# A change to a kernel

A Trainium2 kernel in raw Bass. Each change is traced through the code before it is run; then its result is given, and at the end why.

## The inputs

From the reference program:

~~~python
D_MODEL = 1024
BATCH = 1
SEQ = 1024
DEPTH = 1
DEC_BATCH = 1
DEC_SEQ = 512
PAST_LEN = 128
D_MIX = D_MODEL
HEAD_DIM = 64
CONV_W = 3 * D_MIX // 8
FOURIER_W = D_MIX // 4
SGU_W = D_MIX - CONV_W - FOURIER_W
CONV_HEADS = CONV_W // HEAD_DIM
FOURIER_GROUPS = FOURIER_W // HEAD_DIM
SGU_HEADS = SGU_W // HEAD_DIM
CONV_K = 3
CHUNK = 128
IN_W = 3 * CONV_W + FOURIER_W + 2 * SGU_W
SPLITS = (CONV_W, 2 * CONV_W, 3 * CONV_W, 3 * CONV_W + FOURIER_W, 3 * CONV_W + FOURIER_W + SGU_W)
N_EXPERTS = 16
CAPACITY_FACTOR = 2
D_EXPERT = D_MODEL
N_MOD = 6
EPS = 1e-6
kernel_name = 'hybrid_parallel_conv_fourier_sgu_ec_moe_encoder'
_drawn_inputs = setup_inputs
def setup_inputs(seed: int = 0) -> dict:
    key = jax.random.key(seed)
    ks = jax.random.split(key, 24)
    nrm = jax.random.normal
    f32 = jnp.float32
    return {
        'x_prompt': nrm(ks[0], (BATCH, SEQ, D_MODEL), f32),
        'x_sample': nrm(ks[1], (DEC_BATCH, DEC_SEQ, D_MODEL), f32),
        'c_prompt': nrm(ks[2], (BATCH, D_MODEL), f32),
        'c_sample': nrm(ks[3], (DEC_BATCH, D_MODEL), f32),
        'w_ada': nrm(ks[4], (DEPTH, D_MODEL, N_MOD * D_MODEL), f32) * (0.5 * D_MODEL ** -0.5),
        'b_ada': nrm(ks[5], (DEPTH, N_MOD * D_MODEL), f32) * 0.02,
        'g_mix': 1.0 + 0.02 * nrm(ks[6], (DEPTH, D_MODEL), f32),
        'w_in': nrm(ks[7], (DEPTH, D_MODEL, IN_W), f32) * D_MODEL ** -0.5,
        'conv_w': nrm(ks[8], (DEPTH, CONV_K, CONV_W), f32) * CONV_K ** -0.5,
        'g_sgu': 1.0 + 0.02 * nrm(ks[9], (DEPTH, SGU_W), f32),
        'w_spatial': nrm(ks[10], (DEPTH, SGU_HEADS, CHUNK, CHUNK), f32) * CHUNK ** -0.5,
        'b_spatial': 1.0 + 0.02 * nrm(ks[11], (DEPTH, SGU_HEADS, CHUNK), f32),
        'g_grp': 1.0 + 0.02 * nrm(ks[12], (DEPTH, D_MIX), f32),
        'w_out': nrm(ks[13], (DEPTH, D_MIX, D_MODEL), f32) * D_MIX ** -0.5,
        'g_ffn': 1.0 + 0.02 * nrm(ks[14], (DEPTH, D_MODEL), f32),
        'w_router': nrm(ks[15], (DEPTH, D_MODEL, N_EXPERTS), f32) * D_MODEL ** -0.5,
        'w_gate': nrm(ks[16], (DEPTH, N_EXPERTS, D_MODEL, D_EXPERT), f32) * D_MODEL ** -0.5,
        'w_up': nrm(ks[17], (DEPTH, N_EXPERTS, D_MODEL, D_EXPERT), f32) * D_MODEL ** -0.5,
        'w_down': nrm(ks[18], (DEPTH, N_EXPERTS, D_EXPERT, D_MODEL), f32) * D_EXPERT ** -0.5,
        'g_final': 1.0 + 0.02 * nrm(ks[19], (D_MODEL,), f32),
    }
def setup_inputs(seed=0):
    import zlib
    import numpy as np
    out = dict(_drawn_inputs(seed))
    spreads = {}
    factors = {'g_mix': 5.952,
     'g_sgu': 8.0,
     'b_spatial': 8.0,
     'g_grp': 8.0,
     'g_ffn': 8.0,
     'g_final': 2.829}
    for name, (base, spread) in spreads.items():
        noise = np.random.default_rng([zlib.crc32(name.encode()), seed]).standard_normal(out[name].shape)
        drawn = base * np.exp(spread * noise) if base else spread * noise
        out[name] = __import__('jax').numpy.asarray(drawn.astype(out[name].dtype))
    for name, factor in factors.items():
        out[name] = (out[name] * factor).astype(out[name].dtype)
    return out
~~~

## The kernel

This version passes the check below. Parts that the changes do not touch are left out, as marked.

~~~python
import numpy as np
import concourse.bass as bass
from concourse import mybir
P = 128
D = 1024
KB = D // P
W = (1024, 512)
BASE = (0, W[0])
TOK = sum(W)
NT = TOK // P
GT = 4
GW = GT * P
NG = tuple(w // GW for w in W)
TL = tuple(w // P for w in W)
T0 = (0, TL[0])
CONV_W, FOUR_W, SGU_W = 384, 256, 384
HD = 64
# ... lines 18 to 21 left out
NE = 16
CAP_P, CAP_S = 2 * W[0] // NE, 2 * W[1] // NE
CAP = CAP_P + CAP_S
CAPS = (CAP_P, CAP_S)
AW = 256
N_MIX = 2 * D // GW
N_ADA = N_MIX + 4 * D // AW
RS, SR = 3, 4
CW = 256
N_CH = 12
RAW = 4
SPL = 6
FB = D // P
F32, F32R, U32 = mybir.dt.float32, mybir.dt.float32r, mybir.dt.uint32
ACT = mybir.ActivationFunctionType
# ... lines 37 to 42 stand in the diff
        out += [("zc", i), ("za", i), ("zb", i)]
    out += [("zv", 0), ("zv", 1), ("vt", 0), ("zv", 2), ("vt", 1), ("zf", 0), ("vt", 2), ("zf", 1), ("zu", 0),
            ("ab", 0), ("zu", 1), ("zu", 2)]
    if s:
        return out
    mixed = []
    for n, step in enumerate(out):
        mixed.append(step)
        blocks += step[0] in COL
        if ada < N_ADA and ada - N_MIX < blocks and out[min(n + 1, len(out) - 1)][0] != "vt":
            mixed.append(("ada", ada))
            ada += 1
    assert ada == N_ADA
    return mixed
def ada_cols(j):
    first = GW * j if j < N_MIX else 2 * D + AW * (j - N_MIX)
    return slice(first, first + width_of(j))
def width_of(j):
    return GW if j < N_MIX else AW
def weight_stream():
    out = []
    for s in range(2):
        for kind, i in z_steps(s):
            if kind == "ada":
                out += [("ada", i, q) for q in range(2)]
# ... lines 68 to 75 stand in the diff
def bank_jobs():
    who = {"zc": "act", "za": "dve", "zb": "dve", "zf": "act", "zu": "act", "zv": "act", "vt": "dve"}
    jobs = [(("vec",), "dve")]
    def x_blocks(s):
        return [(("hT", s, g, b), "act" if b % 2 == 0 else "dve") for g in range(NG[s]) for b in range(KB)]
    def router(s, g):
        r = []
        for b in range(KB):
# ... lines 84 to 86 left out
    for j in range(N_MIX):
        if j == N_MIX - 1:
            jobs += x[0:4]
        jobs += [(("ada", j), "dve_mod")] + ([(("mod", j - 1), "dve_mod")] if j else [])
    jobs += [(("mod", N_MIX - 1), "dve_mod")] + x[4:] + [(("wsp", 0), "dve"), (("wsp", 1), "dve")]
    for s in range(2):
        for kind, i in z_steps(s):
            if kind == "ada":
                jobs.append((("ada", i), "dve"))
            elif kind == "ab":
                jobs += [(("ab", s, t), "act" if t % 2 else "dve") for t in range(TL[s])]
            else:
                jobs += [((kind, s, i, g), who[kind]) for g in range(NG[s])]
        if s:
            jobs.append((("idx", 0), "dve"))
# ... lines 102 to 108 stand in the diff
                jobs += router(s, 0)
        jobs += router(s, NG[s] - 1) + [(("lt", s), "dve")]
        if s == 0:
            jobs += x_blocks(1)
        jobs += [(("aff", s, g), "dve") for g in range(NG[s])]
    return jobs + [(("idx", 1), "dve")]
def dft_constants():
    def seq(s):
        half = s // 2
        n = np.arange(s).reshape(s // 256, P, 2)
        n = n.transpose(2, 0, 1).reshape(s // P, P)
        ang = 2 * np.pi * ((n[:, :, None] * np.arange(half)) % s) / s
# ... lines 121 to 127 left out
    return {"dft_0": seq(W[0]), "dft_1": seq(W[1]), "dft_head": head.astype(np.float32),
            "ident": np.eye(P, dtype=np.float32)}
def encoder_kernel(nc, a, y_p, y_s):
    K = 1024
    base = (nc.sbuf_base + 63) // 64 * 64
    def at(name, offset, shape, dt=F32):
        return nc.alloc_sbuf_tensor_at(name, [P] + shape, dt, offset=base + int(offset))
    def pair(name, offsets, shape, dt=F32):
        return [at(f"{name}{s}", offsets[s] * K, shape(W[s]), dt) for s in range(2)]
    hT = pair("hT", (0, 0), lambda w: [2, KB, w], F32R)
    Yhl = pair("Yhl", (0, 0), lambda w: [KB, 2, w], F32R)
    Y = pair("Y", (64, 64), lambda w: [KB, w])
    wring = pair("wring", (96, 32), lambda w: [SR, 2, D], F32R)
    stages = [at("stage0", 84 * K, [2, GW]), at("stage1", 154 * K, [2, AW])]
    wo = at("wo", 96 * K, [KB, 2, D], F32R)
    xg = pair("xg", (128, 32), lambda w: [w // GW, GT, D])
    ht_a = pair("ht_a", (160, 64), lambda w: [2, GW])
    ht_d = pair("ht_d", (164, 68), lambda w: [2, GW])
    xjunk = pair("xjunk", (168, 80), lambda w: [D])
    zc_sb = pair("zc_sb", (128, 80), lambda w: [w])
    a_pad = pair("a_pad", (132, 82), lambda w: [w + 2])
    cv = pair("cv", (137, 85), lambda w: [w])
    zfT = pair("zfT", (142, 88), lambda w: [2, w])
    vF = pair("vF", (150, 92), lambda w: [2, GW])
    vjunk = pair("vjunk", (132, 82), lambda w: [SGU_W])
    brow = at("brow", 76 * K, [4, GW])
# ... lines 154 to 164 stand in the diff
    shf_b = at("shf_b", 168 * K, [D])
    gsf_b = at("gsf_b", 172 * K, [D])
    gffn_b = at("gffn_b", 176 * K, [D])
    h2T = at("h2T", 176 * K, [4, GW])
    xr = at("xr", 64 * K, [2, D])
    x2 = at("x2", 72 * K, [2, D])
    h2 = at("h2", 80 * K, [GT, D])
    lgT = at("lgT", 160 * K, [GW])
    L = at("L", 162 * K, [GT, 2, 32])
    L2 = at("L2", 163 * K, [GT, 2, NE])
    affm = at("affm", 163.5 * K, [TL[0], NE])
    aff = at("aff", 176 * K, [W[0]])
# ... lines 177 to 206 left out
    ones = small("ones", [1])
# ... lines 208 to 239 left out
    jobs = bank_jobs()
    index = {k: n for n, (k, _) in enumerate(jobs)}
    drainer = dict(jobs)
# ... lines 243 to 248 left out
    def wait_filled(eng, *key):
        eng.wait_ge(bank_filled, index[key] + 1)
    def wait_drained(eng, *key):
        eng.wait_ge(drained[drainer[key]], nth[key])
    def bank(*key):
        return ps[:, index[key] % 8, :]
# ... lines 255 to 269 left out
    def wait_used(eng, c):
        if c in ada_parts:
            eng.wait_ge(ada_part_used, ada_parts[c] + 1)
        elif c[0] == "ada":
            wait_filled(eng, "ada", c[1])
# ... lines 275 to 302 left out
    y_hi, y_lo, sq_done, sq_added, var_y, std_y, rsy_ready = sems(
# ... lines 304 to 306 left out
    lg_used, lgt_zero, exp_in, exp_out, aff_ready, topk_ready, routed = sems(
# ... lines 308 to 327 left out
    def load_chunk(eng, e, j):
        slot = raw[:, j % RAW, :]
        if j < 8:
            src = (w_g, w_u)[j % 2][e, :, :, CW * (j // 2):CW * (j // 2 + 1)]
            dst = slot.rearrange("p (k f) -> p k f", k=KB)
        else:
            src = w_d[e, :, 2 * (j - 8):2 * (j - 8) + 2, :]
            dst = slot.rearrange("p (k f) -> p k f", k=2)
        eng.dma_start(dst, src).then_inc(raw_in[j % RAW], 16)
    with nc.Block() as block:
        @block.sync
        def _(sp):
# ... lines 340 to 345 left out
            def load_stream(n):
                c = stream[n]
                if n >= RS:
                    before = stream[n - RS]
                    if before in dft_n:
                        sp.wait_ge(dft_used, dft_n[before] + 1)
                    elif before[0] == "dft":
                        wait_filled(sp, ("even", "odd")[2 * before[2] // TL[before[1]]], before[1], 1)
                    else:
                        sp.wait_ge(ws_lo, split_n[before] + 1)
                slot = wraw[:, n % RS, :]
                if c[0] == "ada":
                    _, j, q = c
# ... lines 359 to 369 left out
                sp.dma_start(slot, src).then_inc(ws_in[n % RS], 16)
# ... lines 371 to 373 left out
            def load_xr(tt):
                sp.dma_start(xr[:, tt % 2, :], x_rows(tt)).then_inc(xr_in[tt % 2], 16)
# ... lines 376 to 381 left out
            for n in range(2 * N_MIX):
                j, h = n // 2, n % 2
                src = w_ada[GW * h:GW * (h + 1), GW * j:GW * (j + 1)].rearrange("(k p) n -> p k n", p=P)
                sp.dma_start(ada_w[:, j, 4 * h:4 * h + 4, :], src).then_inc(ada_in[n], 16)
# ... lines 386 to 388 left out
            for s in range(2):
                stream_until(None if s else ("wi", 1, "zc", 0))
                wait_filled(sp, "ssq", s)
                sp.wait_ge(y_lo, KB * (s + 1))
                load_xr(T0[s])
                load_xr(T0[s] + 1)
                for col, dst, arrived in ((2 * D, gtm_b, gtm_in), (3 * D, shf_b, ffn_in), (4 * D, gsf_b, ffn_in)):
                    sp.dma_start(dst[:, :], mod_d[s:s + 1, col:col + D].to_broadcast([P, D])).then_inc(arrived, 16)
                sp.dma_start(gffn_b[:, :], a["g_ffn"].to_broadcast([P, D])).then_inc(ffn_in, 16)
# ... lines 398 to 401 left out
                else:
                    for s2 in range(2):
                        sp.dma_start(gtf_b[:, s2, :], mod_d[s2:s2 + 1, 5 * D:6 * D].to_broadcast([P, D])
                                     ).then_inc(gtf_in, 16)
                    for j in range(RAW):
                        load_chunk(sp, 0, j)
                for t in range(TL[s]):
                    tt = T0[s] + t
                    sp.wait_ge(h2_ready, tt + 1)
                    sp.dma_start(acc_d[P * tt:P * (tt + 1), :], x2[:, tt % 2, :]).then_inc(x2_out[tt % 2], 16)
                    sp.dma_start(h2_d[P * tt:P * (tt + 1), :], h2[:, tt % GT, :]).then_inc(h2_out[tt % GT], 16)
# ... lines 413 to 419 stand in the diff
                    sp.wait_ge(w_split, e * N_CH + (j + 1))
                    sp.sem_inc(sp_tick, 1)
                    if j < N_CH - RAW:
                        load_chunk(sp, e, j + RAW)
                    else:
                        load_chunk(sp, e + 1, j + RAW - N_CH)
            for j in range(N_CH - RAW):
                sp.wait_ge(w_split, (NE - 1) * N_CH + j + 1)
                load_chunk(sp, NE - 1, j + RAW)
            sp.dma_start(gfin_b[:, :], a["g_final"].rearrange("(a n) -> a n", a=1).to_broadcast([P, D])
                         ).then_inc(gfin_in, 16)
            sp.wait_ge(ye_free, NE + 1)
            for tt in range(NT):
                sp.dma_start(fin[:, tt, :], acc_d[P * tt:P * (tt + 1), :]).then_inc(fin_in[tt], 16)
            for tt in range(NT):
                sp.wait_ge(fin_ready, tt + 1)
                sp.dma_start(out_rows(tt), fin[:, tt, :]).then_inc(fin_out, 16)
            sp.wait_ge(fin_out, 16 * NT)
        @block.gpsimd
        def _(pool):
            pool.memset(ones[:, :], 1.0).then_inc(ones_set, 1)
# ... lines 441 to 450 left out
            for j in range(N_ADA):
                wait_drained(pool, "ada", j)
# ... lines 453 to 465 left out
            def scatter(e, copies):
# ... lines 467 to 471 left out
                pool.indirect_dma_start(acc_d, bass.IndirectOffsetOnAxis(ap=iscat[:, 0:1], axis=0), ye[:, 0, :],
                                        None, compute_op=ALU.add).then_inc(scattered, 16)
                pool.indirect_dma_start(acc_d, bass.IndirectOffsetOnAxis(ap=iscat[0:CAP_S, 1:2], axis=0),
                                        ye[0:CAP_S, 1, :], None, compute_op=ALU.add).then_inc(scattered, 16)
# ... lines 476 to 490 left out
        def _(act):
            n_step, n_split = [0], [0]
            def step(ins):
                ins.then_inc(act_step, 1)
                n_step[0] += 1
            def after_step():
                act.wait_ge(act_step, n_step[0])
            def drain(ins, *key):
                assert drainer[key] == "act"
                ins.then_inc(drained["act"], 1)
            def split_hi(c):
                n = raw_n[c]
                act.wait_ge(ws_in[n % RS], 16 * (n // RS + 1))
                if c[0] == "wo":
                    dst = wo[:, c[1], 0, :]
# ... lines 506 to 513 stand in the diff
                        wait_used(act, ring[ring_n[c] - SR])
                act.activation(dst, wraw[:, n % RS, :], ACT.Copy).then_inc(ws_hi, 1)
            def split_ahead(chunks):
                last = ring_n[chunks[-1]] + SR - 1
                end = len(ring) if ring_n[chunks[0]] >= first_s else first_s
                while n_split[0] <= min(last, end - 1):
                    split_hi(ring[n_split[0]])
                    n_split[0] += 1
# ... lines 522 to 529 left out
            act.activation(silw[:, :, 0:2], silc[:, :].rearrange("p (s k) -> p k s", s=2), ACT.Copy).then_inc(silw_hi, 1)
            def ada_drain(j):
                wait_filled(act, "ada", j)
                wait_drained(act, "ada", j - 1)
                act.activation(ada_lo[0:2, 0:AW], bank("ada", j)[32:34, 0:AW], ACT.Copy).then_inc(ada_lo_ready, 1)
            def x_stats(s, g):
                tt = T0[s] + GT * g
                act.wait_ge(x_in[2 * s + g], 16)
                if s:
                    for i in range(GT):
                        act.wait_ge(h2_out[i], 16 * TL[0] // GT)
# ... lines 541 to 547 left out
            def hT_drains(s, g):
# ... lines 549 to 551 left out
                for b in range(KB):
                    i = n_even + b // 2
                    if b % 2:
                        act.wait_ge(ht_mod, i + 1)
                        act.activation(hT[s][:, 0, b, cols], ht_d[s][:, (b // 2) % 2, :], ACT.Copy).then_inc(hT_hi, 1)
                    else:
# ... lines 558 to 564 left out
                        drain(act.activation(hT[s][:, 0, b, cols], tmp, ACT.Copy), "hT", s, g, b)
            def mixers(s):
                for kind, i in z_steps(s):
# ... lines 568 to 572 left out
                    for g in range(NG[s]):
                        cols = slice(GW * g, GW * (g + 1))
                        if kind == "zc":
# ... lines 576 to 578 left out
                            drain(act.activation(zc_sb[s][:, cols], bank("zc", s, i, g), ACT.Copy), "zc", s, i, g)
                        if kind == "zf":
                            wait_filled(act, "zf", s, i, g)
                            drain(act.activation(zfT[s][:, i, cols], bank("zf", s, i, g), ACT.Copy), "zf", s, i, g)
                        if kind == "zu":
                            wait_filled(act, "zu", s, i, g)
                            if s and not i and not g:
                                act.wait_ge(x2_out[0], 16 * TL[0] // 2)
                                act.wait_ge(x2_out[1], 16 * TL[0] // 2)
                            drain(act.activation(Y[s][:, 5 + i, cols], bank("zu", s, i, g), ACT.Gelu_apprx_tanh),
                                  "zu", s, i, g)
                        if kind == "zv":
# ... lines 591 to 594 left out
                            drain(act.activation(vF[s][:, n % 2, :], bank("zv", s, i, g), ACT.Gelu_apprx_tanh),
                                  "zv", s, i, g)
                    if kind == "ab":
                        act.wait_ge(var_v, s + 1)
                        r = ssv[:, T0[s]:T0[s] + TL[s]]
                        act.activation(r, r, ACT.Sqrt).then_inc(std_v, 1)
                        for t in range(1, TL[s], 2):
                            wait_filled(act, "ab", s, t)
                            drain(act.activation(AB[s][:, t, :, :, :].rearrange("p a b c -> p (a b c)"),
                                                 bank("ab", s, t), ACT.Copy), "ab", s, t)
            def y_split_hi(s, blocks):
                for b in blocks:
# ... lines 607 to 639 stand in the diff
                act.wait_ge(rsy_ready, s + 1)
            def router_drains(s, g):
                for b in range(0, KB, 2):
                    wait_filled(act, "h2T", s, g, b)
                    wait_h2t_slot(act, s, g, b)
                    drain(act.activation(h2T[:, b % 4, :], bank("h2T", s, g, b), ACT.Copy), "h2T", s, g, b)
                wait_filled(act, "lg", s, g)
                if not g:
                    act.wait_ge(lgt_zero, s + 1)
                drain(act.activation(lgT[32 * g:32 * g + NE, :], bank("lg", s, g)[0:NE, :], ACT.Copy), "lg", s, g)
            def residual(s):
                for t in range(TL[s]):
                    tt = T0[s] + t
                    for h in range(2):
# ... lines 654 to 656 left out
                        drain(act.activation(x2[:, tt % 2, GW * h:GW * (h + 1)], bank("out", s, t, 0, h), ACT.Copy,
# ... lines 658 to 663 left out
                    act.activation(h2[:, tt % GT, :], x2[:, tt % 2, :], ACT.Square, accum_out=ss2[:, tt:tt + 1]
# ... lines 665 to 687 left out
            def split(e, j, free=None):
# ... lines 689 to 691 left out
                act.activation(whi[:, j % SPL, :], raw[:, j % RAW, :], ACT.Copy).then_inc(w_hi, 1)
            def tokens_hi(e):
                for k in range(4):
                    act.wait_ge(t_filled, e * 4 + (k + 1))
                    act.activation(xT[:, 2 * k:2 * k + 2, 0:CAP],
                                   ps[:, k, 0:2 * CAP].rearrange("p (a n) -> p a n", a=2), ACT.Copy).then_inc(t_hi, 1)
            def hidden_hi(e, f):
                act.wait_ge(hid_done, e * FB + (f + 1))
                act.activation(hid[:, f, 0:CAP], hidf[:, f % 2, :], ACT.Copy).then_inc(hid_hi, 1)
            def expert(e, last=False):
                for f in range(FB):
                    b = 2 * (f % 2)
                    act.wait_ge(gu_filled, e * FB + (f + 1))
                    act.activation(gu_l[:, f % 2, :, :], ps[:, b:b + 2, CAP:2 * CAP], ACT.Copy).then_inc(lo_copied, 1)
# ... lines 706 to 718 left out
                act.activation(ysl[0:CAP_S, :].rearrange("p (a n) -> p a n", a=2), ps[CAP_S:2 * CAP_S, 6:8, :],
                               ACT.Copy).then_inc(ysl_copied, 1)
# ... lines 721 to 740 left out
        def _(pe):
            order = [0]
            def open_bank(*key):
# ... lines 744 to 746 left out
                if n >= 8:
                    wait_drained(pe, *jobs[n - 8][0])
                return ps[:, n % 8, :]
            def fill(ins):
                ins.then_inc(bank_filled, 1)
            def mm(out, lhsT, rhs, start, stop):
                return pe.matmul(out, lhsT, rhs, start=start, stop=stop, skip_group_check=True)
            def ada_first(j):
                out = open_bank("ada", j)
                for k in range(KB):
                    if k % 4 == 0:
                        pe.wait_ge(ada_in[2 * j + k // 4], 16)
                    ins = pe.matmul(out[0:2, :], silc[:, k:16:KB], ada_w[:, j, k, :], start=k == 0, stop=k == KB - 1)
                fill(ins)
            def mod_columns(j):
                wait_drained(pe, "ada", j)
# ... lines 763 to 766 left out
            def ada(j):
                out = open_bank("ada", j)
                for q in range(2):
                    c = ("ada", j, q)
                    pe.wait_ge(ws_lo, split_n[c] + 1)
                    for k in range(4):
                        for part in range(2):
                            ins = mm(out[0:34, 0:AW], silw[:, 4 * q + k, :], slot_of(c)[:, part, AW * k:AW * (k + 1)],
                                     q == k == part == 0, q == part == 1 and k == 3)
                    fill(ins) if q else ins.then_inc(ada_part_used, 1)
# ... lines 777 to 785 left out
            def w_in_block(s, kind, i):
# ... lines 787 to 789 left out
                for k in range(KB):
                    cols = slice(P * k, P * (k + 1))
                    for w, h in ((0, 0), (0, 1), (1, 0)):
                        for g in range(NG[s]):
                            last = k == KB - 1 and w == 1
                            ins = mm(out[g], slot_of(c)[:, w, cols], hT[s][:, h, k, GW * g:GW * (g + 1)],
# ... lines 796 to 798 left out
            def mixers(s):
                for b in (KB - 2, KB - 1):
                    wait_drained(pe, "hT", s, NG[s] - 1, b)
                pe.wait_ge(hT_lo, (T0[s] + TL[s]) // GT * KB // 2)
                for kind, i in z_steps(s):
# ... lines 804 to 815 left out
                    else:
                        wait_drained(pe, "zf", s, 1, NG[s] - 1)
                        for t in range(TL[s]):
                            half = TL[s] // 2
                            first = 2 * P * (t % half) + t // half
                            out = open_bank("ab", s, t)
                            for fb in range(2):
                                ins = pe.matmul(out[:, 2 * P * fb:2 * P * (fb + 1)],
# ... lines 824 to 826 left out
            def gating(s):
                pe.wait_ge(v_ready, T0[s] + TL[s])
                wait_drained(pe, "wsp", 1)
                for i in range(3):
                    for g in range(NG[s]):
                        out = open_bank("sv", s, i, g)
                        for t in range(GT):
                            for q in range(2):
                                h = 2 * i + q
                                ins = pe.matmul(out[HD * q:HD * (q + 1), P * t:P * (t + 1)],
                                                v[s][:, GT * g + t, HD * h:HD * (h + 1)], wspT[:, h, :],
                                                start=True, stop=True)
                        fill(ins)
            def sequence_dft(s):
                half, tiles = W[s] // 2, TL[s] // 2
                wait_drained(pe, "ab", s, TL[s] - 1)
                wait_drained(pe, "ab", s, TL[s] - 2)
                for par, name in enumerate(("even", "odd")):
                    out = [open_bank(name, s, fb) for fb in range(2)]
                    for m in range(tiles * par, tiles * (par + 1)):
                        n = raw_n["dft", s, m]
                        pe.wait_ge(ws_in[n % RS], 16 * (n // RS + 1))
                        last = m == tiles * (par + 1) - 1
                        for fb in range(2):
                            for ab in range(2):
                                ins = mm(out[fb][:, 0:half], AB[s][:, m, fb, ab, :],
                                         wraw[:, n % RS, half * ab:half * (ab + 1)],
                                         m == tiles * par and not ab, last and ab == 1)
                            if last:
                                fill(ins)
                        if not last:
# ... lines 858 to 864 stand in the diff
                        if s == 0:
                            pe.wait_ge(ws_lo, split_n["wo", blocks[-1]] + 1)
                    for b in blocks:
                        for y, w in ((0, 0), (0, 1), (1, 0)):
                            for h in range(2):
                                last = b == blocks[-1] and y == 1
                                ins = mm(out[h], Yhl[s][:, b, y, tile], wo[:, b, w, GW * h:GW * (h + 1)],
                                         b == blocks[0] and y == w == 0, last)
                                if last:
                                    fill(ins)
            def router(s, g):
                pe.wait_ge(h2_ready, T0[s] + GT * (g + 1))
                lg = ps[:, index["lg", s, g] % 8, :]
                for b in range(KB + 2):
# ... lines 879 to 883 left out
                    if b >= 2:
                        wait_drained(pe, "h2T", s, g, b - 2)
                        if b == 2:
                            wait_drained(pe, *jobs[index["lg", s, g] - 8][0])
                        ins = pe.matmul(lg[0:NE, :], wrt[:, b - 2, :], h2T[:, (b - 2) % 4, :], start=b == 2,
                                        stop=b == KB + 1)
                        if b < KB + 1:
                            ins.then_inc(lg_used, 1)
# ... lines 892 to 915 left out
            for n, heads in enumerate((range(4), range(4, N_SGU))):
                out = open_bank("wsp", n)
                for i, h in enumerate(heads):
                    tr = pe.transpose(out[:, P * i:P * (i + 1)], wsp6[:, h, :], ident[:, :])
                fill(tr)
            for s in range(2):
                mixers(s)
                if s:
                    index_columns(0)
                gating(s)
                sequence_dft(s)
                for t in range(TL[s]):
                    w_out_tile(s, t)
                    if t == 0:
                        pe.wait_ge(sq_added, 5 * (s + 1))
# ... lines 931 to 937 stand in the diff
                        router(s, 0)
                router(s, NG[s] - 1)
                wait_drained(pe, "lg", s, NG[s] - 1)
                out = open_bank("lt", s)
                for t in range(GT):
                    tr = pe.transpose(out[:, 64 * t:64 * (t + 1)], lgT[0:64, P * t:P * (t + 1)], ident[0:64, 0:64])
                fill(tr)
# ... lines 945 to 1019 left out
        def _(dve):
            n_step, n_split = [0], [0]
            def step(ins):
                ins.then_inc(dve_step, 1)
                n_step[0] += 1
            def after_step():
                dve.wait_ge(dve_step, n_step[0])
            def drain(ins, *key):
                ins.then_inc(drained[drainer[key]], 1)
            def split_lo(c):
                dve.wait_ge(ws_hi, split_n[c] + 1)
                pair_of = wo[:, c[1], :, :] if c[0] == "wo" else slot_of(c)
                dve.tensor_tensor(pair_of[:, 1, :], wraw[:, raw_n[c] % RS, :], pair_of[:, 0, :].bitcast(F32),
                                  ALU.subtract).then_inc(ws_lo, 1)
# ... lines 1034 to 1040 left out
            drain(dve.tensor_copy(VT[:, :], bank("vec")[:, 0:V_N]), "vec")
            dve.wait_ge(silw_hi, 1)
            dve.tensor_tensor(silw[:, :, 32:34], silc[:, :].rearrange("p (s k) -> p k s", s=2),
                              silw[:, :, 0:2].bitcast(F32), ALU.subtract).then_inc(silw_ready, 1)
            def ada_drain(j):
                n = width_of(j)
                cols = stage(j)
                wait_filled(dve, "ada", j)
# ... lines 1049 to 1051 left out
                plus_bias = dve.tensor_tensor(cols, bank("ada", j)[0:2, 0:n], brow[0:2, j % 4, 0:n], ALU.add)
                if j < N_MIX:
                    drain(plus_bias, "ada", j)
# ... lines 1055 to 1058 left out
                drain(dve.tensor_tensor(cols, cols, ada_lo[0:2, 0:n], ALU.add), "ada", j)
            def x_norm(s, g):
# ... lines 1061 to 1063 left out
                dve.tensor_scalar(r, ssx[:, tt:tt + GT], 1.0 / D, EPS, ALU.mult, ALU.add).then_inc(var_x, 1)
# ... lines 1065 to 1070 left out
            def hT_drains(s, g):
                cols = slice(GW * g, GW * (g + 1))
                n = (T0[s] // GT + g) * KB // 2
                for i in range(KB // 2):
# ... lines 1075 to 1077 left out
                    dve.tensor_scalar(tmp, bank("hT", s, g, b), gsm[:, s, b:b + 1], modT[:, s, b:b + 1],
                                      ALU.mult, ALU.add).then_inc(ht_mod, 1)
                    wait_drained(dve, "hT", s, g, b - 1)
                    dve.tensor_tensor(hT[s][:, 1, b - 1, cols], ht_a[s][:, i % 2, :],
                                      hT[s][:, 0, b - 1, cols].bitcast(F32), ALU.subtract).then_inc(hT_lo, 1)
                    dve.wait_ge(hT_hi, n + i + 1)
                    drain(dve.tensor_tensor(hT[s][:, 1, b, cols], tmp, hT[s][:, 0, b, cols].bitcast(F32),
# ... lines 1085 to 1093 left out
            def ab_and_v(s):
# ... lines 1095 to 1102 left out
                dve.tensor_scalar(r, r, 1.0 / SGU_W, EPS, ALU.mult, ALU.add).then_inc(var_v, 1)
                for t in range(0, TL[s], 2):
                    wait_filled(dve, "ab", s, t)
                    drain(dve.tensor_copy(AB[s][:, t, :, :, :].rearrange("p a b c -> p (a b c)"), bank("ab", s, t)),
# ... lines 1107 to 1112 left out
            def mixers(s, between):
# ... lines 1114 to 1116 left out
                for kind, i in z_steps(s):
# ... lines 1118 to 1120 left out
                    if kind == "ada":
                        ada_drain(i)
                    for g in range(NG[s]):
                        cols = slice(GW * g, GW * (g + 1))
                        if kind == "za":
                            wait_filled(dve, "za", s, i, g)
                            wait_drained(dve, "zc", s, i, g)
                            drain(dve.tensor_tensor(a_pad[s][:, 1 + GW * g:1 + GW * (g + 1)], bank("za", s, i, g),
                                                    zc_sb[s][:, cols], ALU.mult), "za", s, i, g)
                        if kind == "zb":
                            wait_filled(dve, "zb", s, i, g)
                            drain(dve.tensor_tensor(Y[s][:, i, cols], bank("zb", s, i, g), cv[s][:, cols], ALU.mult),
                                  "zb", s, i, g)
                        if kind == "vt":
                            wait_filled(dve, "vt", s, i, g)
                            drain(dve.tensor_copy(v[s][:, GT * g:GT * (g + 1), P * i:P * (i + 1)],
                                                  bank("vt", s, i, g).rearrange("p (a n) -> p a n", a=GT)),
                                  "vt", s, i, g)
                    if kind == "za":
                        wait_drained(dve, "za", s, i, NG[s] - 1)
                        convolution(s, i)
                    if kind == "ab":
                        ab_and_v(s)
# ... lines 1144 to 1149 stand in the diff
                        wait_filled(dve, "sv", s, i, g)
                        if i or g:
                            wait_drained(dve, *[("sv", s, i, g - 1), ("sv", s, i - 1, NG[s] - 1)][g == 0])
                        step(dve.scalar_tensor_tensor(
                            out=svt[:, :].rearrange("p (a n) -> p a n", a=GT),
                            in0=bank("sv", s, i, g).rearrange("p (a n) -> p a n", a=GT),
                            scalar=VT[:, V_GSGU + i:V_GSGU + i + 1],
                            in1=bsp[:, i:i + 1, :].to_broadcast([P, GT, P]), op0=ALU.mult, op1=ALU.add))
                        after_step()
                        wait_drained(dve, "zu", s, i, g)
                        drain(dve.tensor_tensor(Y[s][:, 5 + i, cols], Y[s][:, 5 + i, cols], svt[:, :], ALU.mult),
                              "sv", s, i, g)
            n_y = [0]
            def y_split_lo(s, blocks):
                for b in blocks:
                    n_y[0] += 1
                    dve.wait_ge(y_hi, n_y[0])
                    dve.scalar_tensor_tensor(out=Yhl[s][:, b, 1, :], in0=Y[s][:, b, :],
                                             scalar=VT[:, V_GGRP + b:V_GGRP + b + 1],
# ... lines 1169 to 1202 stand in the diff
                drain(dve.tensor_copy(ssy[:, tiles, :].rearrange("p t k -> p (t k)"), bank("ssq", s)[:, 0:3 * TL[s]]),
                      "ssq", s)
                wait_drained(dve, "ssq", s)
                for k, width in enumerate((CONV_W, FOUR_W, SGU_W)):
                    dve.tensor_scalar(rsy[:, tiles, k:k + 1], ssy[:, tiles, k:k + 1], 1.0 / width, EPS, ALU.mult,
                                      ALU.add).then_inc(var_y, 1)
                dve.wait_ge(std_y, s + 1)
                dve.reciprocal(rsy[:, tiles, :], rsy[:, tiles, :]).then_inc(rsy_ready, 1)
                dve.wait_ge(rsy_ready, s + 1)
            def router_drains(s, g):
                for b in range(1, KB, 2):
                    wait_filled(dve, "h2T", s, g, b)
                    wait_h2t_slot(dve, s, g, b)
                    drain(dve.tensor_copy(h2T[:, b % 4, :], bank("h2T", s, g, b)), "h2T", s, g, b)
            def residual(s):
                dve.wait_ge(ffn_in, 48 * (s + 1))
                dve.scalar_tensor_tensor(out=gsf_b[:, :], in0=gsf_b[:, :], scalar=1.0, in1=gffn_b[:, :],
                                         op0=ALU.add, op1=ALU.mult).then_inc(gsf_ready, 1)
                dve.wait_ge(gsf_ready, s + 1)
# ... lines 1222 to 1236 stand in the diff
                    after_step()
                    dve.tensor_tensor(o, o, xr[:, tt % 2, :], ALU.add).then_inc(x2_ready, 1)
                    if t == GT:
                        router_drains(s, 0)
                    r = rs2[:, tt:tt + 1]
                    dve.wait_ge(ss2_ready, tt + 1)
                    dve.tensor_scalar(r, ss2[:, tt:tt + 1], 1.0 / D, EPS, ALU.mult, ALU.add).then_inc(var_2, 1)
                    dve.wait_ge(std_2, tt + 1)
                    step(dve.reciprocal(r, r))
                    after_step()
                    hh = h2[:, tt % GT, :]
                    step(dve.scalar_tensor_tensor(out=hh, in0=x2[:, tt % 2, :], scalar=r, in1=gsf_b[:, :],
                                                  op0=ALU.mult, op1=ALU.mult))
                    after_step()
                    dve.tensor_tensor(hh, hh, shf_b[:, :], ALU.add).then_inc(h2_ready, 1)
                router_drains(s, NG[s] - 1)
            def softmax(s):
                n = NG[s]
                wait_filled(dve, "lt", s)
                drain(dve.tensor_copy(L[:, :, :, :].rearrange("p a b c -> p (a b c)"), bank("lt", s)[:, 0:GT * 64]),
                      "lt", s)
                wait_drained(dve, "lt", s)
                for t in range(GT):
                    step(dve.tensor_reduce(smax[:, n * t:n * (t + 1)], L[:, t, 0:n, 0:NE], AX.X, ALU.max))
                after_step()
                for i in range(n * GT):
                    t, g = i // n, i % n
                    ins = dve.tensor_scalar(L2[:, t, g, :], L[:, t, g, 0:NE], smax[:, i:i + 1], None, ALU.subtract)
                    step(ins) if i < n * GT - 1 else ins.then_inc(exp_in, 1)
# ... lines 1266 to 1271 left out
                for i in range(n * GT):
                    t, g = i // n, i % n
                    ins = dve.tensor_scalar(affm[:, GT * g + t, :], L2[:, t, g, :], smax[:, i:i + 1], None, ALU.mult)
                    step(ins) if i < n * GT - 1 else ins.then_inc(aff_ready, 1)
            def aff_drains(s):
                for g in range(NG[s]):
                    wait_filled(dve, "aff", s, g)
                    drain(dve.tensor_copy(aff[0:NE, GW * g:GW * (g + 1)], bank("aff", s, g)[0:NE, :]), "aff", s, g)
# ... lines 1280 to 1290 left out
            def chosen(s):
# ... lines 1292 to 1297 left out
                dve.tensor_copy(gates[0:cap, s, :], bank("idx", s)[0:cap, 0:NE]).then_inc(routed, 1)
# ... lines 1299 to 1301 left out
                drain(dve.memset(tick[:, 0:1], 0.0), "idx", s)
                wait_drained(dve, "idx", s)
            def mod_drain(j):
                wait_filled(dve, "mod", j)
                drain(dve.tensor_copy(modT[:, :, 4 * j:4 * j + 4].rearrange("p s m -> p m s"),
# ... lines 1307 to 1315 left out
            for s in range(2):
                dve.scalar_tensor_tensor(out=gsm[:, s, :], in0=modT[:, s, 8:16], scalar=1.0,
                                         in1=VT[:, V_GMIX:V_GMIX + KB], op0=ALU.add, op1=ALU.mult).then_inc(gsm_ready, 1)
# ... lines 1319 to 1322 left out
            for n, (h0, h1) in enumerate(((0, 4), (4, N_SGU))):
                wait_filled(dve, "wsp", n)
                drain(dve.tensor_copy(wspT[:, h0:h1, :].rearrange("p a n -> p (a n)"),
# ... lines 1326 to 1352 left out
            def tokens_lo(e):
                for k in range(4):
                    dve.wait_ge(t_hi, e * 4 + (k + 1))
                    dve.tensor_tensor(xT[:, 2 * k:2 * k + 2, CAP:2 * CAP],
                                      ps[:, k, 0:2 * CAP].rearrange("p (a n) -> p a n", a=2),
                                      xT[:, 2 * k:2 * k + 2, 0:CAP].bitcast(F32), ALU.subtract).then_inc(t_lo, 1)
# ... lines 1359 to 1364 left out
            def outputs(e):
# ... lines 1366 to 1376 left out
                dve.tensor_tensor(y.rearrange("p (a n) -> p a n", a=2), ps[0:CAP_S, 6:8, :],
                                  ysl[0:CAP_S, :].rearrange("p (a n) -> p a n", a=2), ALU.add).then_inc(ye_sum, 1)
# ... lines 1379 to 1381 left out
            def expert(e, last=False):
                for f in range(FB):
                    b = 2 * (f % 2)
                    dve.wait_ge(lo_copied, e * FB + (f + 1))
                    dve.tensor_tensor(gu[:, f % 2, :, :], ps[:, b:b + 2, 0:CAP], gu_l[:, f % 2, :, :], ALU.add).then_inc(gu_summed, 1)
# ... lines 1387 to 1408 left out
            for t in range(NT):
                dve.wait_ge(ssf_ready, t + 1)
                r = rsf[:, t:t + 1]
                dve.tensor_scalar(r, ssf[:, t:t + 1], 1.0 / D, EPS, ALU.mult, ALU.add).then_inc(var_f, 1)
# ... lines 1413 to 1434 left out
~~~

## The check

Each version is built for the chip and then run in the instruction-level simulator with its race detector on. The run must end, and the outputs must be finite and agree with the reference within bounds. A version can fail by a data race, a semaphore race, a deadlock, NaN or inf, wrong values, a read of memory that it has not written, or a refusal by the build. The simulator fills memory that was never written with NaN and refuses most reads of bytes that still belong to an earlier tile.

## Change 1, to the kernel above

~~~diff
--- before.py
+++ after.py
@@ -37,6 +37,8 @@
 ALU = mybir.AluOpType
 AX = mybir.AxisListType
 V_C, V_GMIX, V_GGRP, V_CONV, V_GSGU, V_N = 0, 16, 24, 32, 41, 44
+NORMS = (0, 2, 1)
+BLOCKS = (range(0, 3), range(3, 5), range(5, 8))
 def z_steps(s):
     out, blocks, ada = [], 0, N_MIX
     for i in range(3):
@@ -68,8 +70,8 @@
             elif kind in COL:
                 out.append(("wi", s, kind, i))
         if s == 0:
-            out += [("wo", b) for b in range(KB - 1)] + [("dft", 0, 0), ("dft", 0, 1), ("wo", KB - 1)]
-            out += [("dft", 0, m) for m in range(2, TL[0])]
+            for m in range(TL[0]):
+                out += [("wo", m), ("dft", 0, m)]
         else:
             out += [("dft", 1, m) for m in range(TL[1])]
     return out
@@ -102,7 +104,7 @@
         jobs += [(("sv", s, i, g), "dve") for i in range(3) for g in range(NG[s])]
         jobs += [(("even", s, fb), "act") for fb in range(2)] + [(("odd", s, fb), "dve") for fb in range(2)]
         for t in range(TL[s]):
-            jobs += [(("out", s, t, k, h), "act" if k == 0 else "dve") for k in range(3) for h in range(2)]
+            jobs += [(("out", s, t, k, h), "act" if k == 0 else "dve") for k in NORMS for h in range(2)]
             if t == 0:
                 jobs.append((("ssq", s), "dve_sums"))
             if t == GT:
@@ -154,11 +156,10 @@
     ada_w = at("ada_w", 0, [N_MIX, KB, GW])
     v = pair("v", (156, 160), lambda w: [w // P, SGU_W])
     AB = pair("AB", (168, 168), lambda w: [w // P, 2, 2, P])
-    SQ = pair("SQ", (168, 168), lambda w: [3, w])
-    sqt = [pair("sqt0", (180, 174), lambda w: [w]), pair("sqt1", (160, 160), lambda w: [w])]
+    SQ = [pair(f"SQ{k}_", o, lambda w: [w]) for k, o in enumerate(((160, 160), (176, 172), (168, 168)))]
+    sqt = [pair(f"sqt{k}_", o, lambda w: [w]) for k, o in enumerate(((164, 162), (180, 174), (172, 170)))]
     wraw = at("wraw", 184 * K, [RS, D])
     svt = at("svt", 196 * K, [GW])
-    e_sb = at("e_sb", 196 * K, [GW])
     ada_lo = at("ada_lo", 196 * K, [GW])
     rows = at("rows", 196 * K, [P])
     gtm_b = at("gtm_b", 164 * K, [D])
@@ -413,7 +414,7 @@
                     if t + 2 < TL[s]:
                         load_xr(tt + 2)
                 if s == 0:
-                    wait_filled(sp, "out", 0, TL[0] - 1, 2, 1)
+                    wait_filled(sp, "out", 0, TL[0] - 1, 1, 1)
                     load_x(1, 0)
             with sp.Fori(0, NE - 1) as e:
                 for j in range(N_CH):
@@ -506,8 +507,6 @@
                     if c[1] == KB - 1:
                         for i in range(2):
                             act.wait_ge(mod_out[i], 16 * N_ADA // 2)
-                    if c[1] == KB - 1:
-                        wait_filled(act, "sv", 0, 2, NG[0] - 1)
                 else:
                     dst = slot_of(c)[:, 0, :]
                     if ring_n[c] >= SR:
@@ -607,33 +606,34 @@
                     act.activation(Yhl[s][:, b, 0, :], Y[s][:, b, :], ACT.Copy,
                                    scale=VT[:, V_GGRP + b:V_GGRP + b + 1]).then_inc(y_hi, 1)
             def mixers_end(s):
+                half = W[s] // 2
+                def w_out_hi(*blocks):
+                    for b in blocks if s == 0 else ():
+                        split_hi(("wo", b))
+                def squares(k):
+                    for n, b in enumerate(BLOCKS[k]):
+                        if n == 2:
+                            act.wait_ge(sq_added, 5 * s + (1, 0, 3)[k])
+                        act.activation((sqt if n else SQ)[k][s][:, :], Y[s][:, b, :], ACT.Square).then_inc(sq_done, 1)
                 wait_filled(act, "zu", s, 2, NG[s] - 1)
-                if s == 0:
-                    for b in range(4):
-                        split_hi(("wo", b))
+                w_out_hi(0, 1)
                 wait_drained(act, "zb", s, 2, NG[s] - 1)
                 y_split_hi(s, range(3))
-                if s == 0:
-                    for b in range(4, KB - 1):
-                        split_hi(("wo", b))
-                half = W[s] // 2
+                w_out_hi(2)
                 wait_drained(act, "sv", s, 2, NG[s] - 1)
                 y_split_hi(s, range(5, KB))
-                if s == 0:
-                    split_hi(("wo", KB - 1))
+                w_out_hi(3, 4)
+                squares(0)
                 for fb in range(2):
                     wait_filled(act, "even", s, fb)
-                    if fb:
-                        wait_drained(act, "odd", s, 0)
-                    drain(act.activation(e_sb[:, 0:half], bank("even", s, fb)[:, 0:half], ACT.Copy), "even", s, fb)
-                wait_drained(act, "odd", s, 1)
-                y_split_hi(s, (3, 4))
-                for b, dst, adds in ((0, SQ[s][:, 0, :], 0), (1, sqt[0][s][:, :], 0), (2, sqt[1][s][:, :], 0),
-                                     (3, SQ[s][:, 1, :], 0), (4, sqt[0][s][:, :], 1), (5, SQ[s][:, 2, :], 0),
-                                     (6, sqt[1][s][:, :], 2), (7, sqt[0][s][:, :], 3)):
-                    if adds:
-                        act.wait_ge(sq_added, 5 * s + adds)
-                    act.activation(dst, Y[s][:, b, :], ACT.Square).then_inc(sq_done, 1)
+                    drain(act.activation(Y[s][:, 3 + fb, half:2 * half], bank("even", s, fb)[:, 0:half], ACT.Copy),
+                          "even", s, fb)
+                w_out_hi(5, 6, 7)
+                squares(2)
+                for fb in range(2):
+                    wait_drained(act, "odd", s, fb)
+                    y_split_hi(s, [3 + fb])
+                squares(1)
                 act.wait_ge(var_y, 3 * (s + 1))
                 r = rsy[:, T0[s]:T0[s] + TL[s], :]
                 act.activation(r, r, ACT.Sqrt).then_inc(std_y, 1)
@@ -858,7 +858,8 @@
                             ins.then_inc(dft_used, 1)
             def w_out_tile(s, t):
                 tile = slice(P * t, P * (t + 1))
-                for k, blocks in enumerate((range(0, 3), range(3, 5), range(5, 8))):
+                for k in NORMS:
+                    blocks = BLOCKS[k]
                     out = [open_bank("out", s, t, k, h) for h in range(2)]
                     if t == 0:
                         pe.wait_ge(y_lo, KB * s + (3, 8, 6)[k])
@@ -931,7 +932,7 @@
                         pe.wait_ge(ones_set, 1)
                         out = open_bank("ssq", s)
                         for n in range(3 * TL[s]):
-                            ins = pe.matmul(out[:, n:n + 1], SQ[s][:, n % 3, P * (n // 3):P * (n // 3 + 1)], ones[:, :],
+                            ins = pe.matmul(out[:, n:n + 1], SQ[n % 3][s][:, P * (n // 3):P * (n // 3 + 1)], ones[:, :],
                                             start=True, stop=True)
                         fill(ins)
                     if t == GT:
@@ -1144,6 +1145,7 @@
                     between()
             def gating(s):
                 dve.wait_ge(bsp_in, 16 * N_SGU)
+                wait_drained(dve, "ada", N_ADA - 1)
                 for i in range(3):
                     for g in range(NG[s]):
                         cols = slice(GW * g, GW * (g + 1))
@@ -1169,34 +1171,39 @@
                                              in1=Yhl[s][:, b, 0, :].bitcast(F32), op0=ALU.mult, op1=ALU.subtract
                                              ).then_inc(y_lo, 1)
             def mixers_end(s):
-                if s == 0:
-                    for b in range(4):
+                half = W[s] // 2
+                def w_out_lo(*blocks):
+                    for b in blocks if s == 0 else ():
                         split_lo(("wo", b))
-                y_split_lo(s, range(3))
-                if s == 0:
-                    for b in range(4, KB - 1):
-                        split_lo(("wo", b))
+                def add_square(n):
+                    k, need = ((0, 2), (0, 3), (2, 5), (2, 6), (1, 8))[n]
+                    dve.wait_ge(sq_done, KB * s + need)
+                    if n:
+                        dve.wait_ge(sq_added, 5 * s + n)
+                    dve.tensor_tensor(SQ[k][s][:, :], SQ[k][s][:, :], sqt[k][s][:, :], ALU.add).then_inc(sq_added, 1)
+                w_out_lo(0)
                 if s:
                     chosen(0)
                 gating(s)
+                w_out_lo(1)
+                y_split_lo(s, range(3))
+                w_out_lo(2)
                 y_split_lo(s, range(5, KB))
-                if s == 0:
-                    split_lo(("wo", KB - 1))
-                half = W[s] // 2
+                w_out_lo(3, 4)
+                add_square(0)
+                add_square(1)
+                w_out_lo(5, 6, 7)
+                add_square(2)
+                add_square(3)
                 for fb in range(2):
                     wait_filled(dve, "odd", s, fb)
                     wait_drained(dve, "even", s, fb)
-                    o = bank("odd", s, fb)[:, 0:half]
-                    step(dve.tensor_tensor(Y[s][:, 3 + fb, 0:half], o, e_sb[:, 0:half], ALU.add))
+                    o, e = bank("odd", s, fb)[:, 0:half], Y[s][:, 3 + fb, half:2 * half]
+                    step(dve.tensor_tensor(Y[s][:, 3 + fb, 0:half], o, e, ALU.add))
                     after_step()
-                    drain(dve.tensor_tensor(Y[s][:, 3 + fb, half:2 * half], e_sb[:, 0:half], o, ALU.subtract),
-                          "odd", s, fb)
+                    drain(dve.tensor_tensor(e, e, o, ALU.subtract), "odd", s, fb)
                 y_split_lo(s, (3, 4))
-                for n, (k, i, need) in enumerate(((0, 0, 2), (0, 1, 3), (1, 0, 5), (2, 1, 7), (2, 0, 8))):
-                    dve.wait_ge(sq_done, KB * s + need)
-                    if n:
-                        dve.wait_ge(sq_added, 5 * s + n)
-                    dve.tensor_tensor(SQ[s][:, k, :], SQ[s][:, k, :], sqt[i][s][:, :], ALU.add).then_inc(sq_added, 1)
+                add_square(4)
                 dve.memset(lgT[:, :], 0.0).then_inc(lgt_zero, 1)
                 wait_filled(dve, "ssq", s)
                 tiles = slice(T0[s], T0[s] + TL[s])
@@ -1222,15 +1229,15 @@
                 dve.wait_ge(gtm_in, 16 * (s + 1))
                 for t in range(TL[s]):
                     tt = T0[s] + t
-                    for k in (1, 2):
+                    for k, before in ((2, 0), (1, 2)):
                         for h in range(2):
                             o = x2[:, tt % 2, GW * h:GW * (h + 1)]
                             wait_filled(dve, "out", s, t, k, h)
-                            wait_drained(dve, "out", s, t, k - 1, h)
+                            wait_drained(dve, "out", s, t, before, h)
                             drain(dve.scalar_tensor_tensor(out=o, in0=bank("out", s, t, k, h),
                                                            scalar=rsy[:, tt, k:k + 1], in1=o, op0=ALU.mult,
                                                            op1=ALU.add), "out", s, t, k, h)
-                    wait_drained(dve, "out", s, t, 2, 1)
+                    wait_drained(dve, "out", s, t, 1, 1)
                     o = x2[:, tt % 2, :]
                     step(dve.tensor_tensor(o, o, gtm_b[:, :], ALU.mult))
                     dve.wait_ge(xr_in[tt % 2], 16 * (tt // 2 + 1))
~~~

### Trace

**Step 1. The hunks in order.**
- Constants: `NORMS = (0, 2, 1)` and `BLOCKS` are added.
- `weight_stream`, s=0: the tail becomes wo0, dft0, wo1, dft1, ... wo7, dft7. This touches ring `wraw` (RS = 3), `ws_in`, `ws_lo` and `dft_used`.
- `bank_jobs`: the "out" jobs follow `NORMS`, which changes PSUM bank numbers and drain counts.
- Allocation: `SQ` becomes three pairs, `sqt` becomes three pairs at new offsets, and `e_sb` goes.
- sync: the wait before `load_x(1, 0)` is now on out (7, 1, 1).
- `split_hi`: the sv wait for wo7 goes.
- ACT `mixers_end`: reordered; "even" drains into the upper half of `Y` blocks 3 and 4; squares come in three groups.
- PE `w_out_tile` follows `NORMS`; the ssq matmuls read `SQ[n % 3][s]`.
- DVE `gating` gains a wait on the last ada; `mixers_end` is reordered; `residual` takes k = 2, then 1.

**Step 2. Can the interleaved stream block?** `load_stream(n)` waits on `stream[n - 3]`. Counting from wo0 = 0, wo(m) at 2m waits for dft(m-2), and dft(m) at 2m+1 waits for the lo split of wo(m-1).
- First trips: dft1 needs wo0 lo, which DVE does before `gating`. wo2 needs dft0 used, hence PE past its gating. That needs DVE `gating`, which waits on nothing from wo2.
- Middle: dft3 needs wo2 lo. ACT has done `y_split_hi(s, range(3))` before `w_out_hi(2)`, so DVE passes `y_split_lo(s, range(3))` and reaches it. dft4 needs wo3 lo, dft5 needs wo4 lo; both are in `w_out_lo(3, 4)`. wo5 needs dft3, the last even tile, so it waits for "even" fb 1 to be filled.
- Last: wo7 needs dft5 used, and dft7 needs wo6 lo, inside `w_out_lo(5, 6, 7)`.

No cycle appears. The definition of `split_n` is left out; hi and lo both run wo0 to wo7 in stream order.

**Step 3. Do the square counts meet?** ACT issues blocks 0, 1, 2, then 5, 6, 7, then 3, 4. Before block 2 it waits for `sq_added` 5s+1, and `add_square(0)` needs only two squares. Before block 7 it waits for 5s+3, and `add_square(2)` needs five. The last add needs eight. DVE reaches `add_square(2)` before its odd loop, while ACT reaches `squares(2)` after the even drains and `w_out_hi(5, 6, 7)`, whose streams need only splits DVE has already passed. The counts agree.

**Step 4. Banks and drain order.** For s=0, number sv 0 to 5, even 6 and 7, odd 8 and 9, out k=0 10 and 11, k=2 12 and 13, k=1 14 and 15, ssq 16. PE opens in that order. Job 14 needs job 6 (even 0) drained, and ssq needs odd 0; both come first. DVE drains k=2 then k=1 in `residual`, matching the job order, with `before` 0 and 2. PE's thresholds `(3, 8, 6)[k]` fit the order 0-2, 5-7, 3-4: k=0 at 3, k=2 at 6, k=1 at 8. The sync wait names k=1, h=1, now the tile's last fill.

**Step 5. Is the removed sv wait missed?** wo7 covers 152K to 160K; its lo half, 156K to 160K, lies over `v0` (156K to 168K), which PE reads for sv. ACT reaches `w_out_hi(5, 6, 7)` after `wait_drained(act, "sv", s, 2, NG[s] - 1)`, which is stronger than a fill, and DVE writes the lo half after its own `gating`. The `mod_out` wait guarding `stage1` (154K to 156K) stays.

**Step 6. The even half in `Y`.** For s=0, blocks 3 and 4 are 76K to 84K, over `brow`. The last reader of `brow` is the ada drain, and `gating` now waits for it; ACT writes after the sv drain. That same added wait orders `svt` after `ada_lo`, both at 196K. For s=1 the blocks are 70K to 74K, over `xr` and `x2`; ACT waited for every `x2_out` at zu. In the odd loop the sum is finished by `after_step()` before `e` is overwritten, and "odd" is drained by the second write, so `y_split_hi(s, [3 + fb])` sees both halves.

**Step 7. Squares over `AB` and `v`.** `AB0` is 168K to 184K, 2K per tile; even reads tiles 0-3 (168K to 176K), odd reads 4-7. `SQ[2]` at 168K and `sqt[2]` at 172K are written after both even fills. `SQ[1]` at 176K and `sqt[1]` at 180K are written after both odd drains. `SQ[0]` at 160K and `sqt[0]` at 164K lie over `v0`, written after the sv drain. For s=1, AB is 168K to 176K and the same split at 172K holds. These writes are ordered after the old readers.

**Step 8. Who takes the bytes of `SQ` next?** Squares now stand at 160K, where `sqt1` used to be. That old buffer was read only by DVE; `SQ[0]` is also read by PE:
`ins = pe.matmul(out[:, n:n + 1], SQ[n % 3][s][:, P * (n // 3):P * (n // 3 + 1)], ones[:, :],`
The next tenant at 160K is `lgT = at("lgT", 160 * K, [GW])`, 160K to 162K. `SQ[0][0]` is 160K to 164K (1024 fp32), and `SQ[0][1]` is 160K to 162K. On DVE the order is:
`add_square(4)`
`dve.memset(lgT[:, :], 0.0).then_inc(lgt_zero, 1)`
`wait_filled(dve, "ssq", s)`

Does anything hold the memset until PE has read? The waits before it are `sq_done` 8 and `sq_added` 4 within the last add; neither comes from the ssq matmuls. The first wait on ssq stands after the memset. PE starts those matmuls on `sq_added` 5(s+1), incremented by the last add, so the memset is free to run beside them or ahead of them. For s=0, trips n = 0, 3, 6, 9 read columns 0 to 511 of `SQ[0]`, exactly the cleared 2K; n = 12 onward reads 162K and up. For s=1 the whole of `SQ[0]` is cleared.

The Trainium skill's architecture overview says the engines run in parallel and synchronize only through semaphores, so issue order on DVE gives PE nothing. This is an unordered write against a read, in both sequences.

**Step 9. The other later tenants.** `gtm_b` (164K), `shf_b` (168K), `gsf_b` (172K) and `gffn_b` (176K) are loaded by sync after `wait_filled(sp, "ssq", s)`, so PE's reads of the remaining square buffers are over. Only `lgT` lacks that wait.

**Step 10. Weighing.** Stream, counts, banks and aliasing into `AB`, `v` and `Y` close. The `lgT` memset against PE's reads of `SQ[0]` does not, on any schedule, because no semaphore orders the pair. If the memset lands first, the convolution sums of squares would be zero and the values wrong too, but the race detector should meet the unordered pair before the outputs are compared. The forecast is a data race in SBUF at 160K during s=0.

Verdict before the run: it fails with a data race (chance of passing: 4 in 100).

### Result

The version failed with a data race.

~~~text
RaceCondition: Single-core race (core 0)
READ(SQ0_0_86) without proper synchronization with prior op WRITE(lgT_110) which is DVE instruction #228, but this READ is only synchronized with DVE instructions through #227.
Prior Instruction I-6062 : DVE Memset out=[dt.float32@lgT_110_set:[[512, 128], [1, 512]]] mode=Const constant=0  update:S[lgt_zero]++1
Current Instruction I-3310 :  PE Matmult wait:S[bank_drained_by_dve]>=56 out=[dt.float32@ps_set+1536:[[4096, 128], [1, 1]]] in=[dt.float32@ones_137_set:[[1, 128], [1, 1]], dt.float32@SQ0_0_86_set:[[1024, 128], [1, 128]]] start_tensor_calc=True stop_tensor_calc=True tile_size=(128, 128) tile_position=(0, 0) 
~~~

## Trying a fix

Step 8 of the trace found this fault. The prior write is the DVE Memset I-6062 of `lgT_110`, DVE instruction #228, with its update of `lgt_zero`; the PE Matmult I-3310 reads `SQ0_0_86` and is synchronized only through #227. The repair must order the memset after the ssq matmuls, and the existing ssq wait does so.

~~~diff
--- before.py
+++ after.py
@@ -1205,6 +1205,6 @@
                 y_split_lo(s, (3, 4))
                 add_square(4)
+                wait_filled(dve, "ssq", s)
                 dve.memset(lgT[:, :], 0.0).then_inc(lgt_zero, 1)
-                wait_filled(dve, "ssq", s)
                 tiles = slice(T0[s], T0[s] + TL[s])
                 drain(dve.tensor_copy(ssy[:, tiles, :].rearrange("p t k -> p (t k)"), bank("ssq", s)[:, 0:3 * TL[s]]),
~~~

The ssq fill rides on PE's last sums matmul, so the memset now follows every read of `SQ[0]` in both sequences. Those matmuls wait for squares and banks, never for `lgt_zero`, so no cycle forms; ACT needs that count only at its lg drain, and its value is unchanged. No space is added. The remaining risk is a second fault in the reordered splits or in left-out lines, which the first race hid. Chance of passing: 85 in 100.

The patched version passed the check.

The run confirms that with the memset behind `wait_filled(dve, "ssq", s)` the check passes, with no deadlock and no further race reported; the patched version was not run on a chip. The patch cures the fault and keeps the whole change. It gives up only the freedom of the memset to run beside the ssq matmuls. It could equally stand after `wait_drained(dve, "ssq", s)`.

## Why change 1 failed

Before the change, 160K held `sqt1`, read only by DVE's adds. The last add's wait on `sq_added` 5s+4 put the final such read before the same memset, and PE read `SQ` at 168K.

The deciding rule comes from the architecture page: engines run in parallel, and unsynced access to the same memory is a real hazard. A chip could therefore clear squares before PE sums them.

The trace in hindsight. Step 8 decided it, and it holds. One link in step 2 is false, without harm: dft0 does not need DVE `gating`. By step 4's numbering, sv 0 to 5 and even 0 and 1 are jobs 0 to 7, so they reuse banks of jobs from before sv 0, and among these fills odd 0 (job 8) is the first that needs sv 0 drained. A clause of step 3 is false as well, also without harm: the loads for `w_out_hi(5, 6, 7)` do not need only splits. By step 2's numbering wo5 waits for "even" fb 1 to be filled, wo6 for dft4 used and wo7 for dft5 used, and dft6, loaded before wo7, waits for the lo split of wo5, which DVE makes inside `w_out_lo(5, 6, 7)` once ACT has made its hi half. Step 10 is too broad for sequence 0: by step 8 an early memset would zero only columns 0 to 511, the first four token tiles.

Recounted: 16K of `AB0` in 2K tiles, wo7 at 152K to 160K, `Y` blocks 3 and 4 at 76K to 84K, and trips n = 0, 3, 6, 9 reading columns 0 to 511 all hold. Step 2 rests in part on the unprinted `split_n`.

The patched version, which only moves the memset, settles the doubts of steps 2 to 7 and 9 for the simulator. Wrong values from an early memset were not run.

To carry over. When a buffer is moved onto an address with other tenants, list every engine that reads it in its new role, and check that the next tenant's first write, a memset included, is ordered after the last of those reads on each engine, by a wait on that read or on something ordered after it, or by an explicit drain where the writing engine made the read itself.
